# A change to a kernel

A Trainium2 kernel in Tile. Each change is traced through the code before it is run; then its result is given, and at the end why.

## The inputs

From the reference program:

~~~python
D_MODEL = 1024
BATCH = 1
SEQ = 256
DEPTH = 2
N_A_LAYERS = DEPTH // 2
N_B_LAYERS = DEPTH - N_A_LAYERS
EXPAND = 2
D_A = EXPAND * D_MODEL
POOL_WINDOWS = (2, 4, 8, 16)
N_POOL_GROUPS = len(POOL_WINDOWS)
POOL_GW = D_A // N_POOL_GROUPS
ATTN_PAIRS = ((128, 1), (512, 4), (2048, 16))
N_GROUPS = len(ATTN_PAIRS)
N_HEADS = 16
HEAD_DIM = D_MODEL // N_HEADS
D_B = N_HEADS * HEAD_DIM
BLK = 128
DN_ALPHA = (2 * DEPTH) ** 0.25
DN_BETA = (8 * DEPTH) ** -0.25
LN_EPS = 1e-5
NEG_INF = -1e30
GRID_W = 64
CTX_LEN = 256
HEAD_DIM_2 = 64
ROPE_THETA = 10000.0
ROPE_FREQS = HEAD_DIM_2 // 4
Q_BLOCK = 128
A_HEADS = 8
A_KV_HEADS = 2
B_HEADS = 4
B_V_DIM = 2 * HEAD_DIM_2
C_HEADS = 8
C_KV_HEADS = 2
C_WINDOW = 128
D_HEADS = 8
NA_ROWS = 8
NA_COLS = 16
EVEN_SPLITS = (A_HEADS * HEAD_DIM_2, A_KV_HEADS * HEAD_DIM_2, A_KV_HEADS * HEAD_DIM_2,
               2 * B_HEADS * HEAD_DIM_2, 2 * B_HEADS * HEAD_DIM_2, B_HEADS * B_V_DIM)
IN_WIDTH = sum(EVEN_SPLITS)
EPS = 1e-6
def setup_inputs(seed=0):
    out = dict(first_inputs(seed))
    for name, value in second_inputs(seed + 1).items():
        if name != "x":
            out[name + "_2"] = value
    return out
def setup_inputs(seed=0):
    import zlib
    import numpy as np
    out = dict(_drawn_inputs(seed))
    spreads = {}
    factors = {'scale_a': 3.795,
     'qk_norm_a_2': 8.0,
     'diff_subln_2': 6.116,
     'sink_c_2': 8.0,
     'rpb_d_2': 8.0}
    for name, (base, spread) in spreads.items():
        noise = np.random.default_rng([zlib.crc32(name.encode()), seed]).standard_normal(out[name].shape)
        drawn = base * np.exp(spread * noise) if base else spread * noise
        out[name] = __import__('jax').numpy.asarray(drawn.astype(out[name].dtype))
    for name, factor in factors.items():
        out[name] = (out[name] * factor).astype(out[name].dtype)
    return out
~~~

## The kernel

This version passes the check below. Parts that the changes do not touch are left out, as marked.

~~~python
import numpy as np
import concourse.bass as bass
import concourse.tile as tile
from concourse import mybir
F32 = mybir.dt.float32
F32R = mybir.dt.float32r
AF = mybir.ActivationFunctionType
ALU = mybir.AluOpType
AX = mybir.AxisListType
PSUM = bass.MemoryType.PSUM
DRAM = bass.MemoryType.DRAM
ALPHA = 4.0 ** 0.25
# ... lines 13 to 24 left out
    for qt in range(2):
# ... lines 26 to 53 left out
class Kern:
    def __init__(self, tc, I, out, dbg=None):
        self.tc, self.nc, self.I, self.out = tc, tc.nc, I, out
# ... lines 57 to 63 stand in the diff
        self.nload = 0
        self.lo = "D"
    def dbg(self, name, ap):
        if name in self.dbgo:
            self.nc.gpsimd.dma_start(self.dbgo[name], ap)
    def defer(self, delay, fn):
        self.due.append((self.clock + delay, fn))
    def run_due(self, everything=False):
        while self.due and (everything or self.due[0][0] <= self.clock):
            _, fn = self.due.pop(0)
            fn()
# ... lines 75 to 97 stand in the diff
        self.drain()
    def stream(self, src):
        nc = self.nc
        k, c = src.shape[1], src.shape[2]
        n = k * c
        ws = self.wp.tile([128, 1024], F32, name="ws", tag="ws", bufs=4)
        nc.sync.dma_start(ws[:, :n].rearrange("p (k c) -> p k c", k=k), src)
        wh = self.wp.tile([128, 1024], F32R, name="wh", tag="wh", bufs=5)
        nc.scalar.copy(wh[:, :n], ws[:, :n])
        wl = self.wp.tile([128, 1024], F32R, name="wl", tag="wl", bufs=5)
        self.nload += 1
        if self.lo[self.nload % len(self.lo)] == "P":
            for i in range(0, n, 512):
                c = slice(i, i + 512)
                nc.gpsimd.tensor_tensor(wl[:, c], ws[:, c], wh[:, c].bitcast(F32), op=ALU.subtract)
        else:
            nc.vector.tensor_sub(wl[:, :n], ws[:, :n], wh[:, :n].bitcast(F32))
        return (wh[:, :n].rearrange("p (k c) -> p k c", k=k),
                wl[:, :n].rearrange("p (k c) -> p k c", k=k))
    def split(self, src, hi, lo):
        self.nc.scalar.copy(hi, src)
        self.nc.vector.tensor_sub(lo, src, hi.bitcast(F32))
    def fm(self, dt=F32R):
        return self.fmp.tile([128, 512], dt, name="fm", tag="fm")
    def fms(self, n, dt=F32R):
        return [self.fm(dt) for _ in range(n)]
    def ps(self, tag):
        return self.pp.tile([128, 512], F32, name="ps", tag="P", bufs=8)
    def t4(self):
        return self.tp.tile([128, 1024], F32, name="t4", tag="t4", bufs=2)
    def t2(self):
        return self.tp.tile([128, 512], F32, name="t2", tag="t2", bufs=5)
# ... lines 130 to 133 left out
    def rstd(self, ss, scale, eps, extra=None):
        nc = self.nc
        n = ss.shape[-1]
        v = self.sm(n)
        if extra is None:
            nc.vector.tensor_scalar(v, ss, scale, eps, op0=ALU.mult, op1=ALU.add)
# ... lines 140 to 146 stand in the diff
        self.nc.sync.dma_start(t, src.partition_broadcast(128))
        return t
    def mm3(self, ps, a, b, start, stop):
        nc = self.nc
        nc.tensor.matmul(ps, a[0], b[0], start=start, stop=False)
        nc.tensor.matmul(ps, a[0], b[1], start=False, stop=False)
        nc.tensor.matmul(ps, a[1], b[0], start=False, stop=stop)
    def up(self, w_src, c0, act, ntok, tags, nk=8, parts=None):
# ... lines 155 to 157 left out
        pss = [self.ps(t) for t in tags]
        parts = parts or ((slice(0, ntok), None),)
        ws = []
        for f0 in range(0, fts, cw // 128):
            src = w_src[:, c0 + f0 * 128:c0 + f0 * 128 + cw].rearrange("(k p) c -> p k c", p=128)
# ... lines 163 to 167 left out
        for pi, (cols, _) in enumerate(parts):
# ... lines 169 to 182 left out
    def mods_loads(self, l, runs, big):
        n = 0
        for run in runs:
            c0 = run[0] * 512
            for kt in range(8):
                rows = self.I["w_mod_2"][l, kt * 128:(kt + 1) * 128]
                tl = []
                for j in range(0, len(run), 2):
                    if big(n):
                        for m in range(j, min(j + 2, len(run))):
                            t = self.fm(F32)
                            self.nc.sync.dma_start(t, rows[:, c0 + m * 512:c0 + m * 512 + 512])
                            tl.append(t)
                    else:
                        t = self.b2.tile([128, 1024], F32, name="mw", tag="mw", bufs=2)
                        self.nc.sync.dma_start(t, rows[:, c0 + j * 512:c0 + j * 512 + 1024])
# ... lines 199 to 213 stand in the diff
        for run in runs:
            n = len(run)
            m = 32 * n
            c0 = run[0] * 512
# ... lines 218 to 224 stand in the diff
                    bmr = bm.rearrange("(j r) c -> r j c", r=32)
                    for i in range(2):
                        nc.gpsimd.dma_start(bmr[i, 0:n], I["b_mod_2"][l, c0:c0 + n * 512].rearrange("(j c) -> j c", j=n))
                    for w, cc in ((0, 4), (1, 10)):
                        if cc in run:
                            j0 = run.index(cc)
                            for i in range(2):
                                nc.gpsimd.dma_start(ng.rearrange("(j r) c -> r j c", r=32)[i, j0:j0 + 2],
                                                    I["norm_g_2"][l, 1 + 2 * w].rearrange("(j c) -> j c", j=2))
                if not queue:
                    fetch()
                tl = queue.pop(0)
# ... lines 237 to 246 stand in the diff
                    j0 = run.index(cc)
                    P = slice(32 * j0, 32 * j0 + 64)
                    nc.vector.tensor_mul(ng[P], ng[P], mr[P])
                    for i in range(2 if l == 0 else 1):
                        nc.gpsimd.dma_start(self.gsc[l][w][i].rearrange("(j c) -> j c", j=2),
                                            ng.rearrange("(j r) c -> r j c", r=32)[i, j0:j0 + 2])
            if run[0] == 10:
                yield 0.0
# ... lines 255 to 262 left out
            for which, cc, col, nrm in ((0, 2, 8, 0), (1, 8, 32, 2)):
                if cc in run:
                    for i in range(2):
                        nc.vector.scalar_tensor_tensor(self.ma[l][:, i, which], modc[:, i, col:col + 8], 1.0,
                                                       self.ncol(l, nrm), op0=ALU.add, op1=ALU.mult)
            yield 0.44
    def gate_tile(self, l, which, i):
        return self.bcast_load(self.gsc[l][which][i])
    def ncol(self, l, n):
        o = {(0, 0): 32, (0, 2): 40, (1, 0): 48, (1, 2): 56}[(l, n)]
        return self.V[:, o:o + 8]
    def setup(self):
# ... lines 275 to 280 stand in the diff
            nc.sync.dma_start(x, I["x"][0, t * 128:(t + 1) * 128])
            self.xt.append(x)
        rows = self.cst.tile([80, 128], F32, name="rows")
        r = 0
        for src in (I["scale_a"][0], I["ln_g"][0], I["ln_b"][0], I["norm_g_2"][0, 0], I["norm_g_2"][0, 2],
                    I["norm_g_2"][1, 0], I["norm_g_2"][1, 2], I["c_2"][0], I["c_ctx_2"]):
            n = src.shape[0] // 128
            nc.gpsimd.dma_start(rows[r:r + n], src.rearrange("(r c) -> r c", c=128))
            r += n
        self.mhalf = self.cst.tile([128, 8], F32, name="mhalf")
# ... lines 291 to 313 left out
            ps = self.ps("B")
# ... lines 315 to 319 left out
    def by_residue(x, t=None):
        if t is None:
            return x.rearrange("p (c b a) -> p c b a", c=4, b=4)
        return x.rearrange("p (c b t a) -> p t a b c", c=4, b=4, t=2)[:, t]
    def hT_evac(self, dst, t, a, b, residues=False):
        nc = self.nc
        def ev(f4, ps):
            h = self.t2()
            for f in range(4):
                ft = f4 * 4 + f
                s = slice(f * 128, f * 128 + 128)
                if f % 2:
                    nc.scalar.activation(h[:, s], ps[:, s], AF.Identity, bias=b[:, ft:ft + 1], scale=a[:, ft:ft + 1])
                else:
# ... lines 334 to 340 stand in the diff
        return ev
    @staticmethod
    def act256(hs, ls):
        def f(k):
            s = slice((k % 2) * 256, (k % 2) * 256 + 256)
            return hs[k // 2][:, s], ls[k // 2][:, s]
        return f
    @staticmethod
    def toks(act, t):
        return lambda k: tuple(x[:, t * 128:t * 128 + 128] for x in act(k))
    def layer_a(self):
        nc, I = self.nc, self.I
        xh, xl = self.fms(4), self.fms(4)
        for f2 in range(4):
            ps = self.ps("B")
# ... lines 356 to 361 left out
        yh, yl = self.fms(8), self.fms(8)
        with self.tc.tile_pool(name="pa", bufs=1) as pa:
# ... lines 364 to 374 left out
            for g in (3, 2, 1, 0):
                ph, pl = self.fms(2), self.fms(2)
                sgs = self.fms(2, F32)
                for fp in range(2):
                    pss = self.up(w_in, g * 512 + fp * 256, act, 256, "AA")
                    for f in range(2):
# ... lines 381 to 393 left out
                        self.split(m, ph[fp][:, f * 256:f * 256 + 256], pl[fp][:, f * 256:f * 256 + 256])
                    pss = self.up(w_in, 2048 + g * 512 + fp * 256, act, 256, "AA")
                    for f in range(2):
                        th = self.t1()
                        nc.scalar.activation(th, pss[f], AF.Tanh, scale=0.5)
                        nc.vector.scalar_tensor_tensor(sgs[fp][:, f * 256:f * 256 + 256], th, 1.0, pss[f],
                                                       op0=ALU.add, op1=ALU.mult)
                if pend is not None:
# ... lines 402 to 418 stand in the diff
        act = self.act256(ph, pl)
        for fp in range(2):
            pss = self.up(I["w_grp_a"][0, g], fp * 256, act, 256, "BB", nk=4)
            for f in range(2):
                ft = g * 4 + fp * 2 + f
                s = slice(f * 256, f * 256 + 256)
                y = self.t1()
                nc.vector.scalar_tensor_tensor(y, pss[f], self.sch[:, ft:ft + 1], sgs[fp][:, s], op0=ALU.mult, op1=ALU.mult)
                self.split(y, yh[ft // 2][:, s], yl[ft // 2][:, s])
    def out_mm(self, w_src, order, act, lag, evac, before=None):
        pss = [[self.ps("A") for _ in range(2)] for _ in range(2)]
        src = w_src.rearrange("(k p) c -> p k c", p=128)
        late = []
        nk = len(order)
# ... lines 433 to 453 left out
    def layer_norm(self, t, pss, gb=None):
# ... lines 455 to 457 left out
        for hf in range(2):
# ... lines 459 to 469 left out
        else:
# ... lines 471 to 473 left out
            for hf in range(2):
                s = slice(hf * 512, hf * 512 + 512)
                nc.vector.scalar_tensor_tensor(n[:, s], r[:, s], rs, gb[1][:, s], op0=ALU.mult, op1=ALU.add)
        return n
    def out_norm(self, w_src, order, act, l):
        nc, I = self.nc, self.I
        g = self.bcast_load(I["ln_g"][l])
        b = self.bcast_load(I["ln_b"][l])
        ns = []
# ... lines 483 to 501 stand in the diff
        wkv = I["w_kv"]
        vt = [self.fms(6, F32) for _ in range(2)]
        for cb in range(6):
            src = wkv[:, 3072 + cb * 512:3072 + cb * 512 + 512].rearrange("(k p) c -> p k c", p=128)
            pss = [self.ps("A") for _ in range(2)]
            ws = [(k0, src[:, k0:k0 + 2, :]) for k0 in range(0, 8, 2)]
# ... lines 508 to 515 left out
            for t, k0, w in seq:
                a = self.toks(act, t)
                for k in range(2):
                    self.mm3(pss[t], a(k0 + k), tuple(x[:, k, :] for x in w), k0 + k == 0, k0 + k == 7)
                self.tick(1.3)
            i0 = nc.vector.tensor_copy(vt[0][cb], pss[0])
            i1 = nc.scalar.copy(vt[1][cb], pss[1])
            if cb == 3:
                with self.tc.issue_after(i0.ins), self.tc.issue_after(i1.ins):
# ... lines 525 to 532 stand in the diff
            nc.gpsimd.dma_start(self.dist, I["dist"])
            for hp in range(8):
                kq = [[], []]
                for g in range(3):
                    kqt = self.fm(F32)
                    for i, wsrc in enumerate((wkv, wq)):
                        p = self.up(wsrc, g * 1024 + hp * 128, act, 256, "A")[0]
                        d = kqt[:, i * 256:i * 256 + 256]
                        if i == 0:
                            nc.scalar.copy(d, p)
                        else:
                            nc.scalar.mul(d, p, 0.125)
                        kq[i].append(d)
# ... lines 546 to 551 stand in the diff
            for fp in range(4):
                pss = self.up(wq, 3072 + fp * 256, act, 256, "AA")
                if fp == 3:
                    self.drain()
                for f in range(2):
                    s = slice(f * 256, f * 256 + 256)
# ... lines 558 to 567 left out
    def attn1(self, hp, q, k, vt, mg):
        nc = self.nc
        sbs = []
        for r in range(2):
            h = hp * 2 + r
            R = slice(64 * r, 64 * r + 64)
            sb = self.pb.tile([128, 2, 512], F32, name="sb")
            nm, ss, rs = self.sm(2), self.sm(2), self.sm(2)
            for qt in range(2):
                Q = slice(qt * 128, qt * 128 + 128)
                ps = self.ps("B")
# ... lines 579 to 594 left out
                ps = self.ps("B")
# ... lines 596 to 603 left out
        o = self.ps("A")
# ... lines 605 to 608 left out
        for n, (g, b, kt, Q) in enumerate(todo):
# ... lines 610 to 613 left out
            if n % 2:
                yield 0.8
        nc.scalar.copy(mg, o[:, 0:256])
    def rms_tile(self, x):
        nc = self.nc
        n = self.t4()
# ... lines 620 to 630 stand in the diff
        n = self.rms_tile(self.X[s][t])
        a = self.ma[l][:, i, which]
        b = self.modc[l][:, i, 24 * which:24 * which + 8]
        return lambda: self.tile_T(n, self.hT_evac(dst, t, a, b))
    def rope(self, dst, src, nh, C, Sn):
        nc = self.nc
        a = self.t2()[:, :nh * 64]
# ... lines 638 to 647 left out
    def head_norm(self, dst, src, nh, hd, eps=1e-6):
# ... lines 649 to 651 left out
        ss = self.sm(nh)
# ... lines 653 to 656 left out
    def tables(self):
        nc, I, cst = self.nc, self.I, self.cst
# ... lines 659 to 698 left out
    def tmT(self, tms, nf, evac):
        nc = self.nc
        for f0 in range(0, nf, 2):
            m = min(2, nf - f0)
            ps = self.ps("B")
            for f in range(m):
                for t in range(2):
                    nc.tensor.transpose(ps[:, f * 256 + t * 128:f * 256 + t * 128 + 128],
# ... lines 707 to 712 stand in the diff
        if ws is None:
            ws = [(k0, self.stream(src[:, k0:k0 + kk, :])) for k0 in range(0, 8, kk)]
        seq = [(s, t, i) for s in sets for t in range(2) for i in range(len(ws))]
        before = dict(before or {})
        pss = {}
        for n, (s, t, i) in enumerate(seq):
            for m in (n, n + 2):
                if m < len(seq) and seq[m][2] == 0 or m == n:
                    fn = before.pop(seq[m][:2], None)
                    if fn is not None:
                        fn()
            if i == 0:
                pss[s, t] = self.ps("A")[:, :wd]
            a = self.toks(acts[s], t)
            k0, w = ws[i]
            for k in range(kk):
                self.mm3(pss[s, t], a(k0 + k), tuple(x[:, k, :] for x in w), k0 + k == 0, k0 + k == 7)
            self.tick(kk * 3 * wd * 0.42e-3)
            if t == 1 and i == len(ws) - 1:
                fin(s, [pss[s, 0], pss[s, 1]])
        return ws
    def copy_T(self, dst, s):
        def f(ft, ps):
            (self.nc.scalar.copy if ft % 2 else self.nc.vector.tensor_copy)(dst[ft][:, s * 256:s * 256 + 256], ps)
        return f
    def soft(self, ps, n, sinkc=None):
        nc = self.nc
        nm, ss = self.sm(1), self.sm(1)
# ... lines 741 to 745 left out
        if sinkc is not None:
# ... lines 747 to 750 left out
            ss = s2
# ... lines 752 to 754 left out
    def pT(self, e, nk, dst, qt):
        nc = self.nc
        ps = self.ps("B")
        for k in range(nk):
            nc.tensor.transpose(ps[:, k * 128:k * 128 + 128], e[:, k * 128:k * 128 + 128], self.ident)
        o = dst[:, :, qt * 128:qt * 128 + 128]
        nc.scalar.copy(o, ps[:, :nk * 128].rearrange("p (k q) -> p k q", k=nk))
    def attn_pairs(self, jobs, lag, mark=None):
        nc = self.nc
        items = [(j, r, qt) for j in range(len(jobs)) for r in range(2) for qt in range(2)]
        st, pts = {}, {}
# ... lines 766 to 772 stand in the diff
                    nc.tensor.matmul(o[64 * r:64 * r + 64, 0:256], v[k][:, vcol[r]:vcol[r] + 64], pts[j, r][:, k, :],
                                     start=k == 0, stop=k == nk - 1, tile_position=(0, 64 * r))
            self.split(o[:, :256], *dst())
# ... lines 776 to 792 stand in the diff
                self.marks.add((mark, j))
                yield jobs[j][0] * 0.48
            m = n - lag
            if 0 <= m < N:
                j, r, qt = items[m]
                nk = jobs[j][0]
                if qt == 0:
                    pts[j, r] = self.b2.tile([128, 4, 256], F32, name="pt", tag="pt", bufs=3)
                self.pT(st.pop(m), nk, pts[j, r][:, :nk], qt)
                if (r, qt) == (1, 1):
                    pv.append((n + 1, j))
                yield nk * 0.11
    def attn_diff(self, sets, qb, kb, v, osl, lag):
# ... lines 806 to 811 left out
        def do_pv(m):
            s, qt, j = items[m]
            nk = 2 + 2 * s
# ... lines 815 to 832 left out
        for n in range(N + lag + 2):
# ... lines 834 to 836 left out
            if n < N:
                s, qt, j = items[n]
                w = (2 + 2 * s) * 128
                es = []
                for m in range(2):
                    R = slice(64 * m, 64 * m + 64)
                    ps = self.ps("B")
# ... lines 844 to 856 left out
            if 0 <= m < N:
                s, qt, j = items[m]
                nk = 2 + 2 * s
# ... lines 860 to 862 left out
    def residual(self, x, srcs, gb):
        nc = self.nc
        ss = self.sm(2)
        ts = [self.t2(), self.t2()]
        for hf in range(2):
            nc.scalar.activation(ts[hf], srcs[hf], AF.Square, scale=1.0 / 32, accum_out=ss[:, hf:hf + 1])
        r = self.rstd(ss[:, 0:1], None, 1e-6, extra=ss[:, 1:2])
# ... lines 870 to 898 stand in the diff
        vb = self.fms(4, F32)
        def raw(ps, scale=None):
            t = self.t2()[:, :ps.shape[-1]]
            if scale is None:
                nc.scalar.copy(t, ps)
            else:
                nc.scalar.mul(t, ps, scale)
            return t
        def fin_qa(s, pss):
            outs = []
            for t in range(2):
                n = self.t2()
                self.head_norm(n, pss[t], 8, 64)
                if s == 1:
                    self.rope(n, n, 8, *self.rq[t])
# ... lines 914 to 921 stand in the diff
                nc.scalar.copy(va[:, (s * 2 + t) * 128:(s * 2 + t) * 128 + 128], pss[t][:, 128:256])
                n = self.t2()
# ... lines 924 to 926 left out
                else:
                    v = n[:, 0:128].rearrange("p (h d) -> p h d", h=2)
# ... lines 929 to 935 stand in the diff
                for t in range(2):
                    n = raw(pss[t], scale)
                    if s == 1:
                        self.rope(n, n, 8, *self.rp[t])
                    outs.append(n)
                self.defer(6.0 if s else 2.0, lambda: self.tmT(outs, 4, self.copy_T(dst, s)))
            return f
        def fin_vb(s, pss):
# ... lines 944 to 951 stand in the diff
            def f(k):
                if k not in o:
                    o[k] = (self.fm(), self.fm())
# ... lines 955 to 974 stand in the diff
        self.flush()
    def need_side(self, mark):
        while mark not in self.marks:
            self.step()
        return None
    def dup(self, n):
        v = n[:, 0:128].rearrange("p (h d) -> p h d", h=2)
# ... lines 982 to 987 stand in the diff
            self.residual(self.X[s][t], pss, g)
            then(t)
        self.out_mm(self.I["w_out_2"][l], list(range(8)), osl(s), 4, ev, before)
    def mlp0(self):
        nc, I = self.nc, self.I
        joint = self.j1
        self.lo = "DP"
        ctx, x = slice(0, 256), slice(256, 512)
# ... lines 996 to 1003 stand in the diff
                self.weave(mods, 0.15)
            for hf in range(2):
                pss = [self.ps("A") for _ in range(4)]
                src = I["w_mlp_out_2"][0, c * 1024:(c + 1) * 1024, hf * 512:hf * 512 + 512].rearrange("(k p) c -> p k c", p=128)
                last = c == 3 and hf == 1
                if last:
                    self.drain()
# ... lines 1011 to 1040 left out
    def hidden(self, l, c, act, ntok, first=None):
# ... lines 1042 to 1063 left out
    def mlp1(self):
        nc, I = self.nc, self.I
        act = self.act1
        self.lo = "D"
        for f in self.xT:
            f()
        pss = [[self.ps("A") for _ in range(2)] for _ in range(2)]
        for c in range(4):
# ... lines 1072 to 1074 left out
            for k in range(8):
# ... lines 1076 to 1084 left out
                for t, (k_, kt_, w_) in todo:
                    a = self.toks(ha, t)(k_)
                    for hf in range(2):
                        self.mm3(pss[t][hf], a, tuple(z[:, 0, hf * 512:hf * 512 + 512] for z in w_), kt_ == 0, kt_ == 31)
                    self.tick(1.3)
        g = self.gate_tile(1, 1, 0)
# ... lines 1091 to 1097 stand in the diff
        for half in range(2):
            d0 = 5 - half
            for h in range(8):
                off = (h * 15 + d0) * 31 + 15
                src = self.toep[off:off + 64 * (self.toepW - 1)].rearrange("(q w) -> q w", w=self.toepW - 1)
                src = bass.AP(tensor=src.tensor, offset=src.offset, ap=[list(src.ap[0]), [31, 6], [1, 64]])
                nc.gpsimd.dma_start(T[h][64 * half:64 * half + 64].rearrange("p (i c) -> p i c", i=6), src)
# ... lines 1105 to 1113 left out
    def layer1(self):
        nc, I = self.nc, self.I
        acts = {s: self.act256(*self.hs1[s]) for s in (0, 1)}
# ... lines 1117 to 1125 stand in the diff
                nc.scalar.copy(t, ps)
            else:
                nc.scalar.mul(t, ps, scale)
            return t
        def qcopy(dst):
            def f(ft, ps):
                (nc.scalar.copy if ft % 2 else nc.vector.tensor_copy)(dst[ft // 2][:, (ft % 2) * 256:(ft % 2) * 256 + 256], ps)
            return f
        def fin_qc(s, pss):
            outs = []
# ... lines 1136 to 1143 stand in the diff
                nc.scalar.copy(vc[:, (s * 2 + t) * 128:(s * 2 + t) * 128 + 128], pss[t][:, 128:256])
                n = self.t2()
                nc.vector.tensor_copy(n[:, 0:128], pss[t][:, 0:128])
                if s == 1:
# ... lines 1148 to 1154 stand in the diff
        def fin_kd(s, pss):
            outs = [raw(p) for p in pss]
            self.defer(1.5, lambda: self.tmT(outs, 4, self.copy_T(kd, s)))
        def fin_vd(s, pss):
            for t in range(2):
                (nc.scalar.copy if t else nc.vector.tensor_copy)(vd[s * 2 + t], pss[t])
        self.in_block(1, acts, 1280, 512, (0, 1), fin_kd, hT)
        self.lo = "DP"
        self.in_block(1, acts, 512, 256, (0, 1), fin_kv)
        self.in_block(1, acts, 0, 512, (1,), fin_qc)
        qd = self.fms(2, F32)
        vd = self.fms(4, F32)
        oh, ol = self.fms(4), self.fms(4)
        oact = self.act256(oh, ol)
        vcv = [vc[:, k * 128:k * 128 + 128] for k in range(4)]
        jc, jd = [], []
        for f in range(4):
            kv = f // 2
            def hook(r, qt, ps):
# ... lines 1174 to 1187 stand in the diff
        self.drain()
        self.flush()
        m2 = self.mods(1, ([10, 11],), ahead=4, big=lambda n: True)
        self.weave(self.attn_pairs(jd, 2, "d"), 2.5, 1.0)
        hs = (self.fms(4), self.fms(4))
        self.act1 = self.act256(*hs)
        self.xT = []
# ... lines 1195 to 1201 left out
        self.drain()
        self.flush()
        for _ in m2:
            pass
    def run(self, stage=9):
        tc, nc, I = self.tc, self.nc, self.I
        from contextlib import ExitStack
        with ExitStack() as es:
            P = lambda name, bufs, **k: es.enter_context(tc.tile_pool(name=name, bufs=bufs, **k))
# ... lines 1211 to 1237 stand in the diff
                    self.layer_b()
                    self.ctx_in()
                    self.out_norm(I["w_out_b"][0], list(range(8)), self.y2, 1)
# ... lines 1241 to 1250 left out
def kernel(**inputs):
# ... lines 1252 to 1254 left out
    arrays, I = {}, {}
    host = {k: np.ascontiguousarray(v) for k, v in inputs.items()}
    host.update(host_constants())
    for name, a in host.items():
        arrays[f"in_{name}_dram"] = a
        I[name] = nc.dram_tensor(f"in_{name}_dram", a.shape, mybir.dt.from_np(a.dtype), kind="ExternalInput").ap()
# ... lines 1261 to 1265 left out
~~~

## The check

Each version is built for the chip and then run in the instruction-level simulator with its race detector on. The run must end, and the outputs must be finite and agree with the reference within bounds. A version can fail by a data race, a semaphore race, a deadlock, NaN or inf, wrong values, a read of memory that it has not written, or a refusal by the build. The simulator fills memory that was never written with NaN and refuses most reads of bytes that still belong to an earlier tile. Tile gives a tile its slot at its first write; tiles of one tag take their slots in the order in which the code first writes them, while other ready work may be reordered; a deadlock over slots is found when the kernel is built. The race detector takes semaphore waits and drains, with what follows from them, as order. Queue order serves between TensorE's matmuls and transposes, except in the row-tile case below; on another engine it does not order a compute instruction's write after an earlier compute instruction's read, whatever the distance. It also counts as data races, when nothing orders them, two engines on one PSUM bank and 32-partition quadrant, reads included; two matmuls from different row tiles of one tiling mode into one bank and quadrant; and two Pool instructions in which different Q7 cores both read or both write the same 16 partitions, the cores being counted from each operand's start partition. A wait on an engine's compute instruction covers its earlier compute instructions. Most reads of SBUF or PSUM bytes last written under another tensor's name are refused, padding included.

## Change 1, to the kernel above

~~~diff
--- before.py
+++ after.py
@@ -57,7 +57,7 @@
         self.dbgo = dbg or {}
         self.clock = 0.0
         self.due = []
-        self.side = None
+        self.sides = []
         self.budget = 0.0
         self.ratio = 0.0
         self.marks = set()
@@ -75,23 +75,28 @@
     def tick(self, us):
         self.clock += us
         self.run_due()
-        if self.side is not None:
+        if self.sides:
             self.budget += us * self.ratio
-            while self.budget > 0 and self.side is not None:
+            while self.budget > 0 and self.sides:
                 self.step()
     def step(self):
+        gen = self.sides.pop(0)
         try:
-            self.budget -= next(self.side)
+            self.budget -= next(gen)
+            self.sides.append(gen)
         except StopIteration:
-            self.side = None
+            pass
     def weave(self, gen, ratio, delay=0.0):
-        self.drain()
-        self.side, self.ratio, self.budget = self.after_due(gen), ratio, -delay * ratio
+        if not self.sides:
+            self.budget = 0.0
+        self.sides.append(self.after_due(gen))
+        self.ratio = ratio
+        self.budget -= delay * ratio
     def after_due(self, gen):
         self.run_due(True)
         yield from gen
     def drain(self):
-        while self.side is not None:
+        while self.sides:
             self.step()
     def flush(self):
         self.run_due(True)
@@ -140,7 +145,7 @@
         else:
             nc.vector.tensor_scalar(v, ss, eps, extra, op0=ALU.add, op1=ALU.add)
         r = self.sm(n)
-        nc.gpsimd.tensor_tensor(r, v, self.mhalf[:, :n], op=ALU.pow)
+        self.pow = nc.gpsimd.tensor_tensor(r, v, self.mhalf[:, :n], op=ALU.pow)
         return r
     def bcast_load(self, src):
         t = self.gbp.tile([128, 1024], F32, name="gb", tag="gb", bufs=2)
@@ -199,15 +204,17 @@
                         tl += [t[:, 0:512], t[:, 512:1024]]
                 n += 1
                 yield tl
-    def mods(self, l, runs, ahead=0, big=lambda n: False):
+    def mods(self, l, runs, ahead=0, big=lambda n: False, upto=99):
         nc, I = self.nc, self.I
         modc = self.modc[l]
         loads = self.mods_loads(l, runs, big)
         queue = []
+        loaded = []
         def fetch():
             t = next(loads, None)
             if t is not None:
                 queue.append(t)
+                loaded.append(0)
         for _ in range(ahead):
             fetch()
         yield 0.0
@@ -218,7 +225,7 @@
             ps = self.ps("M")
             for kt in range(8):
                 if kt == 4:
-                    bm, ng = self.t2(), self.t2()
+                    bm, ng = self.fm(F32), self.fm(F32)
                     for t, on in ((bm, True), (ng, 4 in run or 10 in run)):
                         if on:
                             nc.gpsimd.memset(t, 0.0)
@@ -237,10 +244,10 @@
                 for j in range(n):
                     nc.tensor.matmul(ps[32 * j:32 * j + 32, :], self.S[:, kt, :], tl[j],
                                      start=kt == 0, stop=kt == 7, tile_position=(0, 32 * j))
-                if ahead:
+                if ahead and len(loaded) < upto:
                     fetch()
                 yield 0.94
-            mr = self.t2()
+            mr = self.fm(F32)
             nc.vector.tensor_add(mr[:m], ps[:m], bm[:m])
             for w, cc in ((0, 4), (1, 10)):
                 if cc in run:
@@ -275,6 +282,8 @@
         nc, I = self.nc, self.I
         self.ident = self.cst.tile([128, 128], F32, name="ident")
         nc.sync.dma_start(self.ident, I["ident"])
+        self.identr = self.cst.tile([128, 128], F32R, name="identr")
+        nc.gpsimd.tensor_copy(self.identr, self.ident)
         self.xt = []
         for t in range(2):
             x = self.xtp.tile([128, 1024], F32, name="xt", tag="xt")
@@ -334,7 +343,8 @@
                     nc.vector.tensor_scalar(h[:, s], ps[:, s], a[:, ft:ft + 1], b[:, ft:ft + 1], op0=ALU.mult, op1=ALU.add)
                 hi, lo = dst(ft)
                 if residues:
-                    self.split(h[:, s].rearrange("p (a b c) -> p a b c", a=8, b=4), self.by_residue(hi, t), self.by_residue(lo, t))
+                    v = h[:, s].rearrange("p (a b c) -> p a b c", a=8, b=4)
+                    self.split(v, self.by_residue(hi, t), self.by_residue(lo, t))
                     continue
                 c = slice(t * 128, t * 128 + 128)
                 self.split(h[:, s], hi[:, c], lo[:, c])
@@ -402,17 +412,21 @@
                     self.grp(pend, yh, yl)
                 pend = (g, ph, pl, sgs)
             self.grp(pend, yh, yl)
-        if self.side is not None:
+        if self.sides:
             self.step()
         self.hh, self.hl = self.fms(4), self.fms(4)
         order = [g * 4 + i for g in (3, 2, 1, 0) for i in range(4)]
-        ns = self.out_norm(I["w_out_a"][0], order, self.act256(yh, yl), 0)
+        ns, pw = self.out_norm(I["w_out_a"][0], order, self.act256(yh, yl), 0)
         def norm_T(t):
             self.tile_T(ns[t], self.hT_evac(self.act256(self.hh, self.hl), t, self.V[:, 16:24], self.V[:, 24:32], True))
-            for _ in range((3, 1)[t] if self.side is not None else 0):
+            for _ in range((3, 1)[t] if self.sides else 0):
                 self.step()
         for t in range(2):
             norm_T(t)
+        with self.tc.issue_after(pw.ins):
+            for n in ns:
+                for z, op in ((self.lng[0], ALU.mult), (self.lng[1], ALU.add)):
+                    nc.gpsimd.tensor_tensor(n, n, z, op=op)
     def grp(self, p, yh, yl):
         nc, I = self.nc, self.I
         g, ph, pl, sgs = p
@@ -483,19 +497,8 @@
         def ev(t, pss):
             ns.append(self.layer_norm(t, pss, (g, b) if l else None))
         self.out_mm(w_src, order, act, 4, ev)
-        if l == 0:
-            hs = []
-            for n in ns:
-                h = self.xtp.tile([128, 1024], F32, name="xt", tag="xt")
-                nc.gpsimd.tensor_tensor(h, n, g, op=ALU.mult)
-                nc.gpsimd.tensor_tensor(h, h, b, op=ALU.add)
-                hs.append(h)
-            self.xt = hs
-        else:
-            self.xt = ns
-        for t in range(2):
-            self.dbg(f"h{l}_{t}", self.xt[t])
-        return ns
+        self.lng = (g, b)
+        return ns, self.pow
     def layer_b(self):
         nc, I = self.nc, self.I
         act = self.act256(self.hh, self.hl)
@@ -525,8 +528,7 @@
                     self.tables()
         wq = I["w_in_b"][0]
         mg = self.fms(4, F32)
-        mods = self.side
-        self.side = None
+        mods = self.sides.pop(0) if self.sides else None
         with self.tc.tile_pool(name="pb", bufs=2) as pb:
             self.pb = pb
             self.dist = pb.tile([128, 2, 512], F32, name="dist", bufs=1)
@@ -546,6 +548,7 @@
                     if mods is not None:
                         if next(mods, None) is None:
                             mods = None
+                self.drain()
                 self.weave(self.attn1(hp, kq[1], kq[0], vt, mg[hp // 2][:, (hp % 2) * 256:(hp % 2) * 256 + 256]), 0.69)
             self.ratio = 0.6
             yh, yl = self.fms(4), self.fms(4)
@@ -620,11 +623,11 @@
         ss = self.sm(2)
         for hf in range(2):
             c = slice(hf * 512, hf * 512 + 512)
-            nc.scalar.activation(n[:, c], x[:, c], AF.Square, scale=1.0 / 32, accum_out=ss[:, hf:hf + 1])
+            nc.scalar.activation(n[:, c], x[hf], AF.Square, scale=1.0 / 32, accum_out=ss[:, hf:hf + 1])
         r = self.rstd(ss[:, 0:1], None, 1e-6, extra=ss[:, 1:2])
         for hf in range(2):
             c = slice(hf * 512, hf * 512 + 512)
-            nc.vector.tensor_scalar_mul(n[:, c], x[:, c], r)
+            nc.vector.tensor_scalar_mul(n[:, c], x[hf], r)
         return n
     def norm_T(self, s, t, l, which, dst):
         i = 1 - s
@@ -707,6 +710,27 @@
                                         tms[t][:, (f0 + f) * 128:(f0 + f) * 128 + 128], self.ident)
             for f in range(m):
                 evac(f0 + f, ps[:, f * 256:f * 256 + 256])
+    def stack(self, n):
+        q = self.t4().bitcast(F32R)
+        v = q.rearrange("p (h s d) -> p h s d", h=8, s=2)
+        self.split(n.rearrange("p (h d) -> p h d", h=8), v[:, :, 0], v[:, :, 1])
+        return q
+    def stackT(self, tms, dst):
+        nc = self.nc
+        for f in range(4):
+            ps = self.ps("B")
+            for r in range(2):
+                for t in range(2):
+                    nc.tensor.transpose(ps[:, r * 256 + t * 128:r * 256 + t * 128 + 128].bitcast(F32R),
+                                        tms[t][:, (2 * f + r) * 128:(2 * f + r) * 128 + 128], self.identr)
+            (nc.scalar.copy if f % 2 else nc.vector.tensor_copy)(dst[f], ps)
+    def score2(self, ps, w, q, r, qt, k):
+        c = slice(r * 256 + qt * 128, r * 256 + qt * 128 + 128)
+        for i in range(2):
+            self.nc.tensor.matmul(ps[:, :w], q[:, c], k[i][:, :w], start=i == 0, stop=i == 1)
+    def split_T(self, dst, s):
+        c = slice(s * 256, s * 256 + 256)
+        return lambda f, ps: self.split(ps, dst[f][0][:, c], dst[f][1][:, c])
     def in_block(self, l, acts, c0, wd, sets, fin, before=None, ws=None):
         kk = 1024 // wd
         src = self.I["w_in_2"][l, :, c0:c0 + wd].rearrange("(k p) c -> p k c", p=128)
@@ -766,7 +790,7 @@
         N = len(items)
         pv = []
         def do_pv(j):
-            nk, q, ks, v, vcol, dst, hook, sinks = jobs[j]
+            nk, score, v, vcol, dst, hook, sinks = jobs[j]
             o = self.ps("M")
             for k in range(nk):
                 for r in range(2):
@@ -776,17 +800,16 @@
         for n in range(N + lag + 1):
             if n < N:
                 j, r, qt = items[n]
-                nk, q, ks, v, vcol, dst, hook, sinks = jobs[j]
-                R = slice(64 * r, 64 * r + 64)
+                nk, score, v, vcol, dst, hook, sinks = jobs[j]
                 w = nk * 128
                 ps = self.ps("B")
-                nc.tensor.matmul(ps[:, :w], q[R, qt * 128:qt * 128 + 128], ks[r][R, :w], start=True, stop=True)
+                score(ps, r, qt)
                 if hook is not None:
                     hook(r, qt, ps)
                 e, rc = self.soft(ps, w, None if sinks is None else sinks[r])
                 nc.vector.tensor_scalar_mul(e, e, rc)
                 st[n] = e
-                yield w * 1.67e-3
+                yield w * 0.85e-3
             if pv and n >= pv[0][0]:
                 j = pv.pop(0)[1]
                 do_pv(j)
@@ -870,29 +893,31 @@
         for hf in range(2):
             s = slice(hf * 512, hf * 512 + 512)
             nc.vector.scalar_tensor_tensor(ts[hf], srcs[hf], r, gb[:, s], op0=ALU.mult, op1=ALU.mult)
-            nc.vector.tensor_add(x[:, s], x[:, s], ts[hf])
+            nc.vector.tensor_add(x[hf], x[hf], ts[hf])
     def joint_slots(self):
         return self.fms(8), self.fms(8)
     @staticmethod
     def half(joint, s):
         return lambda k: (joint[0][k][:, s * 256:s * 256 + 256], joint[1][k][:, s * 256:s * 256 + 256])
+    def ctx_load(self, queue):
+        tiles = [self.fms(2, F32) for _ in range(2)]
+        for t in range(2):
+            for hf in range(2):
+                queue.dma_start(tiles[t][hf], self.I["ctx_2"][0, t * 128:(t + 1) * 128, hf * 512:hf * 512 + 512])
+        return tiles
     def ctx_in(self):
         nc, I = self.nc, self.I
-        self.X = {1: None, 0: []}
-        for t in range(2):
-            c = self.xtp.tile([128, 1024], F32, name="xt", tag="xt")
-            nc.sync.dma_start(c, I["ctx_2"][0, t * 128:(t + 1) * 128])
-            self.X[0].append(c)
+        self.X = {1: None, 0: self.ctx_load(nc.sync)}
         self.j0 = self.joint_slots()
         for t in range(2):
-            self.defer(3.0 + t, self.norm_T(0, t, 0, 0, self.half(self.j0, 0)))
+            self.defer(7.0 + 2 * t, self.norm_T(0, t, 0, 0, self.half(self.j0, 0)))
     def layer0(self):
         nc, I = self.nc, self.I
-        self.X[1] = self.xt
+        self.X[1] = [(x[:, 0:512], x[:, 512:1024]) for x in self.xt]
         self.lo = "DP"
         acts = {s: self.half(self.j0, s) for s in (0, 1)}
-        qa = self.fms(4, F32)
-        ka = self.fms(2, F32)
+        qa = [self.fms(4), self.fms(4)]
+        ka = [self.fms(2) for _ in range(2)]
         va = self.fm(F32)
         qb = self.fms(4, F32)
         kb = self.fms(4, F32)
@@ -914,8 +939,8 @@
                 else:
                     v = n.rearrange("p (h d) -> p h d", h=8)
                     nc.vector.tensor_mul(v, v, self.gq.unsqueeze(1).to_broadcast([128, 8, 64]))
-                outs.append(n)
-            self.defer(9.0 if s else 7.0, lambda: self.tmT(outs, 4, self.copy_T(qa, s)))
+                outs.append(self.stack(n))
+            self.defer(10.0 if s else 8.0, lambda: self.stackT(outs, qa[s]))
         def fin_kv(s, pss):
             outs = []
             for t in range(2):
@@ -929,7 +954,7 @@
                     nc.vector.tensor_mul(v, v, self.gk.unsqueeze(1).to_broadcast([128, 2, 64]))
                 self.dup(n)
                 outs.append(n[:, 256:512])
-            self.defer(8.0 if s else 5.0, lambda: self.tmT(outs, 2, self.copy_T(ka, s)))
+            self.defer(8.0 if s else 5.0, lambda: self.tmT(outs, 2, self.split_T(ka, s)))
         def fin_b(dst, scale):
             def f(s, pss):
                 outs = []
@@ -944,8 +969,9 @@
             for t in range(2):
                 (nc.scalar.copy if t else nc.vector.tensor_copy)(vb[s * 2 + t], pss[t])
         xT = {(1, t): self.norm_T(1, t, 0, 0, acts[1]) for t in range(2)}
-        self.in_block(0, acts, 0, 512, (0, 1), fin_qa, xT)
+        self.in_block(0, acts, 768, 512, (0, 1), fin_b(qb, 0.125), xT)
         self.in_block(0, acts, 512, 256, (0, 1), fin_kv)
+        self.in_block(0, acts, 0, 512, (0, 1), fin_qa)
         o = {}
         def osl(s):
             c = slice(s * 256, s * 256 + 256)
@@ -955,20 +981,26 @@
                 return o[k][0][:, c], o[k][1][:, c]
             return f
         vav = [va[:, k * 128:k * 128 + 128] for k in range(4)]
-        js = [(2 + 2 * s, qa[f][:, s * 256:s * 256 + 256], (ka[f // 2], ka[f // 2]), vav, (f // 2 * 64, f // 2 * 64),
-               lambda s=s, f=f: osl(s)(f), None, None)
-              for f, s in ((0, 0), (1, 0), (0, 1), (2, 0), (1, 1), (3, 0), (2, 1), (3, 1))]
-        self.weave(self.attn_pairs(js, 2), 1.05, 9.5)
-        self.in_block(0, acts, 768, 512, (0, 1), fin_b(qb, 0.125))
+        js = [(2 + 2 * s, lambda ps, r, qt, s=s, f=f: self.score2(ps, 256 + 256 * s, qa[s][f], r, qt, ka[f // 2]),
+               vav, (f // 2 * 64, f // 2 * 64), lambda s=s, f=f: osl(s)(f), None, None)
+              for f, s in ((0, 0), (1, 0), (0, 1), (1, 1), (2, 0), (3, 0), (2, 1), (3, 1))]
+        self.weave(self.attn_pairs(js, 3), 0.6, 11.0)
         self.in_block(0, acts, 1280, 512, (0, 1), fin_b(kb, None))
         wv = self.in_block(0, acts, 1792, 512, (0,), fin_vb)
         self.lo = "D"
-        self.weave(self.attn_diff((0, 1), qb, kb, vb, osl, 2), 1.35)
+        self.weave(self.attn_diff((0, 1), qb, kb, vb, osl, 2), 0.65)
         self.in_block(0, acts, 1792, 512, (1,), fin_vb, ws=wv)
-        self.out_proj(0, osl, 0, lambda t: None, lambda k: self.need_side(("o", 0)) if k >= 4 else None)
+        self.X[0] = self.ctx_load(nc.gpsimd)
+        m1 = self.mods1 = self.mods(1, ([0, 1, 2, 3], [4, 5, 6, 7], [8, 9]), ahead=3, big=lambda n: n < 8, upto=8)
+        next(m1)
+        def fill(k):
+            if k >= 4:
+                self.need_side(("o", 0))
+            self.tick(next(m1))
+        self.out_cols(0, osl, 0, fill)
         self.j1 = self.joint_slots()
         for t in range(2):
-            self.defer(4.0 + 2 * t, self.norm_T(0, t, 0, 1, self.half(self.j1, 0)))
+            self.defer(7.0 + 2 * t, self.norm_T(0, t, 0, 1, self.half(self.j1, 0)))
         self.xT = []
         self.out_proj(0, osl, 1, lambda t: self.xT.append(self.norm_T(1, t, 0, 1, self.half(self.j1, 1))),
                       lambda k: self.need_side(("o", 1)) if k >= 4 else None)
@@ -982,6 +1014,23 @@
         w = n[:, 256:512].rearrange("p (h r d) -> p h r d", h=2, r=2)
         for r in range(2):
             self.nc.gpsimd.tensor_copy(w[:, :, r], v)
+    def out_cols(self, l, osl, s, fill):
+        g = self.gate_tile(l, 0, 1 - s)
+        pss = [[None, None], [None, None]]
+        for hf in range(2):
+            src = self.I["w_out_2"][l, :, hf * 512:hf * 512 + 512].rearrange("(k p) c -> p k c", p=128)
+            for t in range(2):
+                pss[t][hf] = self.ps("A")
+            for k0 in range(0, 8, 2):
+                w = self.stream(src[:, k0:k0 + 2, :])
+                fill(k0)
+                for t in range(2):
+                    for k in range(2):
+                        a = self.toks(osl(s), t)(k0 + k)
+                        self.mm3(pss[t][hf], a, tuple(x[:, k, :] for x in w), k0 + k == 0, k0 + k == 7)
+                    self.tick(1.3)
+        for t in range(2):
+            self.residual(self.X[s][t], pss[t], g)
     def out_proj(self, l, osl, s, then, before=None):
         g = self.gate_tile(l, 0, 1 - s)
         def ev(t, pss):
@@ -996,8 +1045,13 @@
         xT = self.xT
         act = lambda k: (joint[0][k], joint[1][k])
         accs = [self.b2.tile([128, 1024], F32, name="acc", tag="acc", bufs=4) for _ in range(4)]
-        first = ((ctx, None), (x, lambda: [f() for f in xT]))
-        mods = self.mods(1, ([0, 1, 2, 3], [4, 5, 6, 7], [8, 9]))
+        mods = self.mods1
+        def x_in():
+            for n, f in zip((2, 2), xT):
+                for _ in range(n):
+                    next(mods)
+                f()
+        first = ((ctx, None), (x, x_in))
         for c in range(4):
             hh, hl = self.hidden(0, c, act, 512, first if c == 0 else None)
             if c == 0:
@@ -1091,7 +1145,7 @@
         for t in range(2):
             x = self.X[1][t]
             self.residual(x, pss[t], g)
-            nc.sync.dma_start(self.out[0, t * 128:(t + 1) * 128], x)
+            nc.sync.dma_start(self.out[0, t * 128:(t + 1) * 128], self.xt[t])
     def bias_tiles(self):
         nc = self.nc
         T = self.T = [self.fm(F32)[:, 0:384] for _ in range(8)]
@@ -1117,9 +1171,9 @@
         self.lo = "P"
         hT = {(1, t): self.xT[t] for t in range(2)}
         kd = self.fms(4, F32)
-        kc = self.fms(2, F32)
+        kc = [self.fms(2) for _ in range(2)]
         vc = self.fm(F32)
-        qc = self.fms(2, F32)
+        qc = self.fms(4)
         def raw(ps, scale=None):
             t = self.t2()[:, :ps.shape[-1]]
             if scale is None:
@@ -1136,8 +1190,8 @@
             for t in range(2):
                 n = raw(pss[t], 0.125)
                 self.rope(n, n, 8, *self.rp[t])
-                outs.append(n)
-            self.defer(4.0, lambda: self.tmT(outs, 4, qcopy(qc)))
+                outs.append(self.stack(n))
+            self.defer(5.0, lambda: self.stackT(outs, qc))
         def fin_kv(s, pss):
             outs = []
             for t in range(2):
@@ -1148,7 +1202,7 @@
                     self.rope(n[:, 0:128], n[:, 0:128], 2, *self.rp[t])
                 self.dup(n)
                 outs.append(n[:, 256:512])
-            self.defer(4.0, lambda: self.tmT(outs, 2, self.copy_T(kc, s)))
+            self.defer(4.0, lambda: self.tmT(outs, 2, self.split_T(kc, s)))
         def fin_qd(s, pss):
             outs = [raw(p, 0.125) for p in pss]
             self.defer(1.5, lambda: self.tmT(outs, 4, qcopy(qd)))
@@ -1174,14 +1228,17 @@
                 c = 384 if qt == 0 else 256
                 nc.vector.tensor_add(ps[:, c:c + 128], ps[:, c:c + 128], self.cmask[:, qt])
             sinks = [(self.sink[:, 2 * f + r:2 * f + r + 1], self.sink[:, 8 + 2 * f + r:9 + 2 * f + r]) for r in range(2)]
-            jc.append((4, qc[f // 2][:, (f % 2) * 256:(f % 2) * 256 + 256], (kc[kv], kc[kv]), vcv, (kv * 64, kv * 64),
+            jc.append((4, lambda ps, r, qt, f=f: self.score2(ps, 512, qc[f], r, qt, kc[f // 2]), vcv, (kv * 64, kv * 64),
                        lambda f=f: oact(f), hook, sinks))
             def hook2(r, qt, ps, f=f):
                 i0 = 2 - 2 * qt
                 nc.vector.tensor_add(ps[:, 256:512], ps[:, 256:512], self.T[2 * f + r][:, i0 * 64:i0 * 64 + 256])
-            jd.append((4, qd[f // 2][:, (f % 2) * 256:(f % 2) * 256 + 256], (kd[f], kd[f]), vd, (f * 128, f * 128 + 64),
-                       lambda f=f: oact(4 + f), hook2, None))
-        self.weave(self.attn_pairs(jc, 2, "c"), 1.2, 7.0)
+            def score(ps, r, qt, f=f):
+                R = slice(64 * r, 64 * r + 64)
+                c = (f % 2) * 256 + qt * 128
+                nc.tensor.matmul(ps, qd[f // 2][R, c:c + 128], kd[f][R, :], start=True, stop=True)
+            jd.append((4, score, vd, (f * 128, f * 128 + 64), lambda f=f: oact(4 + f), hook2, None))
+        self.weave(self.attn_pairs(jc, 3, "c"), 0.5, 9.0)
         self.in_block(1, acts, 1792, 512, (0, 1), fin_vd)
         self.bias_tiles()
         self.in_block(1, acts, 768, 512, (1,), fin_qd)
@@ -1211,27 +1268,23 @@
             es.enter_context(tc.manual_schedule(engines={mybir.EngineType.PE}))
             self.cst = P("cst", 1)
             self.wp = P("wp", 4)
-            self.xtp = P("xt", 4)
+            self.xtp = P("xt", 2)
             self.gbp = P("gb", 2)
             self.smp = P("sm", 16)
             self.tp = P("tp", 2)
-            self.fmp = P("fm", 36)
+            self.fmp = P("fm", 40)
             self.pp = P("pp", 1, space=PSUM)
             self.dp = P("dp", 1, space=DRAM)
             def phase(name, fn):
                 with tc.tile_pool(name="ph" + name, bufs=2) as self.b2:
                     fn()
-                for k in ("m0", "f0", "m1"):
-                    if k == name:
-                        for s_ in (0, 1):
-                            for t in range(2):
-                                self.dbg(f"{k}_{s_}{t}", self.X[s_][t])
             def block1():
                 self.setup()
                 mods = None
                 if stage >= 2:
                     mods = self.mods(0, ([0, 1, 2, 3], [4, 5, 6, 7], [8, 9, 10, 11]), ahead=4, big=lambda n: n < 3)
-                self.side, self.ratio = mods, 0.0
+                if mods is not None:
+                    self.sides, self.ratio = [mods], 0.0
                 self.layer_a()
                 if stage >= 2:
                     self.toeplitz()
~~~

### Trace

1. Hunks in order.
- `sides`, `tick`, `step`, `weave`, `drain`: several side generators run round-robin, and `weave` no longer drains.
- `rstd`: keeps the Pool `pow` instruction as `self.pow`.
- `mods`: gains `upto`; `bm`, `ng`, `mr` move from tag `t2` to tag `fm`.
- `setup`: new `identr` (F32R, 512 B per partition), written by a Pool copy.
- `hT_evac`: a renamed view only.
- `layer_a` and `out_norm`: gain and bias are applied in place on `ns` by Pool; the `self.xt` assignments are removed.
- `layer_b`: pops `mods` from `sides`, with an explicit `drain` before `weave`.
- `rms_tile`, `residual`: `x` becomes a pair of halves.
- New `stack` (tag `t4`), `stackT`, `score2`, `split_T`: hi/lo F32R scores in PSUM tag `P`.
- `attn_pairs`: a `score` callback.
- `ctx_load`, `ctx_in`, `layer0`: ctx sits in `fm` tiles and is loaded twice; block order changes; `self.X[1]` is built from `self.xt`; `out_cols` is new; `mods1` starts early.
- `mlp0`, `mlp1`: `mods1` is reused; the output DMA reads `self.xt[t]`.
- `layer1`: `kc` becomes F32R pairs and `qc` four F32R tiles; lag 3.
- `run`: `xt` 4→2 bufs, `fm` 36→40.

2. SBUF space. `xt` loses 2 × 4096 = 8192 B per partition and `fm` gains 4 × 2048 = 8192 B. The net growth is the 512 B of `identr`. The total cannot be formed, since `pa`, `sm` and the tables are left out.

3. Who writes `self.xt`? In the printed lines, `setup` fills it with `self.xt.append(x)` from `I["x"]`. The diff removes `self.xt = hs` and `self.xt = ns`. No printed line assigns `self.xt` again, so the list keeps the two tiles of `setup`. `run` calls `self.out_norm(I["w_out_b"][0], ..., 1)` and drops the returned `ns`. Do the contents of those tiles still follow the residual stream? That depends on whether `n` in `layer_norm` is `self.xt[t]` itself or a fresh tile.

4. What the passing code shows about `n`. The lines of `layer_norm` that create `n` are left out. The passing counts constrain them. With `xt` at 4 bufs, the passing code allocates 2 tiles in `setup`, 2 for `hs` and 2 for ctx in `ctx_in`. For l=1 it sets `self.xt = ns`, and these tiles live as `X[1]` to the final DMA. They cannot be tag `t4`: `rms_tile` calls `self.t4()` with `bufs=2` while `X[1]` is live, and that would never get a slot. Two readings remain:
- (a) `n` is a fresh `xt` tile. At `ctx_in`, `hs` (2) and ctx (2) hold all four slots, since `ctx_in` precedes the l=1 `out_norm`. A fresh `ns[0]` would need `hs[0]` released first, which works only through the intermediate `r`.
- (b) `n` is `self.xt[t]`, overwritten in place. Then l=0 has x (2) plus `hs` (2), and l=1 has `hs` (2) plus ctx (2): exactly 4 both times, and `self.xt = ns` is a no-op.

Reading (b) matches the constant 4 with no forced reuse. It also gives the new count: in-place x (2), ctx moved to `fm`, total 2 = `P("xt", 2)`. Under (b), `self.xt` holds n after l=0, n·g+b after the Pool pass, and the l=1 result afterwards. Under (a) the new version would leave `setup`'s tiles live to the end with no slot for `ns`. The counts favour (b).

5. In-place Pool pass. `nc.gpsimd.tensor_tensor(n, n, z, op=op)` is traced after both `norm_T(t)` calls, so the `tile_T` reads of raw `ns[t]` come first and Tile adds the write-after-read wait. The multiply and add on one `n` use all 128 partitions from partition 0, so each core keeps its own 16. `issue_after(pw.ins)` points back at an earlier Pool instruction and forms no cycle. `g`, `b` hold both `gb` slots until this pass ends; the next `bcast_load` printed is in the l=1 `out_norm`, much later.

6. `stack` and tag `t4` (2 bufs). `fin_qa` takes two `t4` tiles and defers `stackT` by 8.0 for s=0. One (s,t) unit ticks 4 × 2·3·512·0.42e-3 ≈ 5.2, so set 1 ends 10.3 later. `stackT` for s=0 is traced before `fin_qa(1)` asks for slots. In `layer0`, `xT` takes two `t4` tiles whose readers run in the first `in_block`, now the qb block; `fin_qa` comes two blocks later. In `layer1`, `hT` is consumed in the `fin_kd` block, before `fin_qc`. The slots are free each time.

7. Layout of the scores. `v[:, :, 0]` is hi and `v[:, :, 1]` is lo, so head h occupies columns h·128..h·128+127 as [hi|lo]. `stackT` puts head 2f+r, token tile t at columns r·256+t·128, the slice `score2` reads. `dup` repeats each kv head twice, so `ka[f//2]` holds k on partitions 0–63 and 64–127. The two matmuls give (qh+ql)·kh + (qh+ql)·kl, with `start` on the first only and `w` ≤ 512, one bank. For f=3: `ka[1]`, the same kv head as before.

8. Legality. F32R matmul operands produced by a ScalarE copy and a VectorE subtract are the `stream`/`split` pattern. The F32R transpose has input, output and identity all F32R, four bytes, and the Trainium skill, PSUM — Partial Sum Buffer, says a transpose writes its input dtype uncast. `identr` is written by a Pool engine copy before first use. On a Pool engine write to float32r the Trainium skill does not say; this stays open.

9. Trace order in `layer0`. `stackT` for s=1 is deferred 10.0; the weave starts with budget −6.6 at ratio 0.6, about 11, and `after_due` calls `run_due(True)` anyway. The second `weave` no longer drains, so `attn_diff` interleaves with `attn_pairs`. `vb[2]`, `vb[3]` are written by the next `in_block` (10.3 ticks, budget about 6.7 shared by both generators), and the s=0 items come first by `sets=(0, 1)`; the item list is left out. `out_cols` reads `osl(0)(0..3)` without its own mark. Jobs (2,0) and (3,0) are jobs 4 and 5. Three blocks at 0.6 supply about 12.4 + 6.2 + 6.7, minus 6.6, so 18.7; jobs 0–5 cost about 4 × 2.7 + 2 × 5.4 = 21.6. At k0=4 `need_side(("o", 0))` steps both generators further, but k0=2 reads `osl(0)(2)` = job 4, done at about 2·2.7+2·5.4+2.7 = 18.9 when running alone. Ticks and `fill` add about 2 per k0 at 0.65. The margin is thin, and sharing with `attn_diff` narrows it. The costs of `attn_diff` are left out, and further ticks inside left-out lines cannot be counted.

10. `mods1` count. One `next` primes it, eight `fill` calls cover kt 0–7 of run 0, and four more in `x_in` give a 0.0, the 0.44 and two kt of run 1. No `StopIteration` occurs. The `ps("M")` bank is held across `out_cols` (4 banks), leaving 3 for attention. The ctx reload is valid, because `X[0]` is unmodified before it.

11. Weighing. No printed line gives a certain fault. The open risks are, in order: a read of `osl(0)(2)` traced before its write (step 9), a slot deadlock on `fm` or `P`, reading (a) of step 4, and a refusal over F32R or the 512 B. The riskiest access is `osl(s)(k0 + k)` in `out_cols`, covered for k≥4 by `self.need_side(("o", 0))` and below that by the weave budget alone. The forecast is a pass, with modest confidence.

Verdict before the run: it passes the check (chance of passing: 52 in 100).

### Result

The version read memory that it had not written, or went out of bounds.

~~~text
RuntimeError: Attempt to read data for sbuf tensor fm_7363 (id: 1193) accessed memory that's potentially conflicting with
  - fm_7268 (line 126, 
~~~

## Trying a fix

Step 9 likely names the fault: `fm_7363`, probably `o[2]`, is read in `out_cols` over bytes of `fm_7268`; the message is cut after "line 126". Repair: pair job 7 marked done before `mods1` claims `fm` slots, which also covers `osl(1)(0..3)` in `out_proj`.

~~~diff
--- before.py
+++ after.py
@@ -985,5 +985,5 @@
                vav, (f // 2 * 64, f // 2 * 64), lambda s=s, f=f: osl(s)(f), None, None)
               for f, s in ((0, 0), (1, 0), (0, 1), (1, 1), (2, 0), (3, 0), (2, 1), (3, 1))]
-        self.weave(self.attn_pairs(js, 3), 0.6, 11.0)
+        self.weave(self.attn_pairs(js, 3, "a"), 0.6, 11.0)
         self.in_block(0, acts, 1280, 512, (0, 1), fin_b(kb, None))
         wv = self.in_block(0, acts, 1792, 512, (0,), fin_vb)
@@ -991,4 +991,5 @@
         self.weave(self.attn_diff((0, 1), qb, kb, vb, osl, 2), 0.65)
         self.in_block(0, acts, 1792, 512, (1,), fin_vb, ws=wv)
+        self.need_side(("a", 7))
         self.X[0] = self.ctx_load(nc.gpsimd)
         m1 = self.mods1 = self.mods(1, ([0, 1, 2, 3], [4, 5, 6, 7], [8, 9]), ahead=3, big=lambda n: n < 8, upto=8)
~~~

Jobs finish in order, so mark 7 puts the writes of o[0] to o[3], both halves, before every projection read. By then qa, ka and va are done: qb, kb, vb take 12 `fm` slots, o at most 16, ctx 4, leaving 8 of 40 for weight loads of four tiles each. The extra steps also advance `attn_diff`, whose vb is complete. A slot deadlock from the changed interleaving, or a fault hidden later, remains possible; a pass is likelier. Chance of passing: 70 in 100.

The patched version passed the check.

The pass confirms that ordering the pair writes before the projections cures the fault; the patched version was not run on a chip. It does not confirm that `fm_7363` is `o[2]`, which the try guesses. `out_cols` needs jobs 0, 1, 4 and 5 alone, so waiting for job 7 gives up overlap of the later pair jobs with it. A wait in `fill` for `k < 4` was another place, with `out_proj` guarded likewise. The try's count of `fm` slots leaves out `bm`, which `mods` now takes from `fm` too, and the `ob` tiles of `attn_diff`, so the eight slots are not for weight loads alone.

## Why change 1 failed

The rule: Tile orders a read only after writes traced before it, so a consumer traced ahead of its producer gets no wait on that producer. In the passing kernel `weave` began with `self.drain()`, and weaving `attn_diff` therefore finished `attn_pairs` before `out_proj`. On a chip the projection would consume stale SBUF data and corrupt `X[0]` (not run).

The trace in hindsight. Step 9 reached the place and left it open. It says "k0=2 reads `osl(0)(2)` = job 4", but `for k in range(2)` with `k0 + k` also reads `osl(0)(3)`, job 5. The step held both sums, 18.7 supplied and 21.6 needed, and compared job 4's 18.9 alone, calling the margin "thin". "Three blocks at 0.6" is off: the third runs at 0.65, as its 6.7 shows.

Adding 2.9 for the ticks of `out_cols` through `fill(2)` gives 21.6. `do_pv(5)` comes after 22.5 once lag 3 is counted: scores 8.70, `pT` 7.04, earlier `do_pv` 6.72. That is a shortfall even before `attn_diff` takes its share of the last 9.6.

Steps 1 and 9 noted that `weave` no longer drains, but no step asked what the removed `self.drain()` had guaranteed. Step 11, "No printed line gives a certain fault", was therefore false. The patched version passed with the other risks that step ranked left in place: the F32R scores, the 512 B and the `xt` count were not touched.

To carry over. When a drain of an interleaved generator is removed, list every tile the generator writes and find, for each index its consumer loop reads, the line that forces the write to be traced first. Where only a tick budget covers it, add the budget up against the latest producer, lag included.
